# A change to a kernel

A Trainium2 kernel in raw Bass. Each change is traced through the code before it is run; then its result is given, and at the end why.

## The inputs

From the reference program:

~~~python
D_MODEL = 2048
BATCH = 1
SEQ = 256
DEPTH = 2
HEAD_DIM = 128
ATTN_HEADS = 12
ATTN_WIDTH = ATTN_HEADS * HEAD_DIM
DILATION_PATTERNS = ((128, 1), (512, 4), (2048, 16))
ATTN_BLOCK = 128
CONV_WIDTH = 1536
CONV_KERNEL = 3
RET_HEADS = 12
RET_HEAD_DIM = 128
RET_WIDTH = RET_HEADS * RET_HEAD_DIM
RET_CHUNK = 128
ROPE_BASE = 10000.0
NORM_EPS = 1e-6
IN_WIDTHS = (ATTN_WIDTH, ATTN_WIDTH, ATTN_WIDTH, ATTN_WIDTH,
             CONV_WIDTH, CONV_WIDTH, CONV_WIDTH, CONV_WIDTH,
             RET_WIDTH, RET_WIDTH, RET_WIDTH, RET_WIDTH,
             D_MODEL, D_MODEL, D_MODEL)
N_IN = sum(IN_WIDTHS)
kernel_name = "hybrid_dilated_conv_retention_gated_merge"
_drawn_inputs = setup_inputs
def setup_inputs(seed: int = 0) -> dict:
    key = jax.random.key(seed)
    ks = jax.random.split(key, 11)
    f32 = jnp.float32
    x = jax.random.normal(ks[0], (BATCH, SEQ, D_MODEL), f32)
    pre_norm_g = 1.0 + 0.1 * jax.random.normal(ks[1], (DEPTH, D_MODEL), f32)
    post_norm_g = 1.0 + 0.1 * jax.random.normal(ks[2], (DEPTH, D_MODEL), f32)
    w_in = jax.random.normal(ks[3], (DEPTH, D_MODEL, N_IN), f32) * (D_MODEL ** -0.5)
    conv_w = jax.random.normal(ks[4], (DEPTH, CONV_KERNEL, CONV_WIDTH), f32) * (CONV_KERNEL ** -0.5)
    conv_b = 0.02 * jax.random.normal(ks[5], (DEPTH, CONV_WIDTH), f32)
    w_branch_a = jax.random.normal(ks[6], (DEPTH, ATTN_WIDTH, D_MODEL), f32) * (ATTN_WIDTH ** -0.5)
    w_branch_c = jax.random.normal(ks[7], (DEPTH, CONV_WIDTH, D_MODEL), f32) * (CONV_WIDTH ** -0.5)
    w_branch_r = jax.random.normal(ks[8], (DEPTH, RET_WIDTH, D_MODEL), f32) * (RET_WIDTH ** -0.5)
    w_out = jax.random.normal(ks[9], (DEPTH, D_MODEL, D_MODEL), f32) * (D_MODEL ** -0.5)
    return {"x": x, "pre_norm_g": pre_norm_g, "post_norm_g": post_norm_g, "w_in": w_in,
            "conv_w": conv_w, "conv_b": conv_b, "w_branch_a": w_branch_a,
            "w_branch_c": w_branch_c, "w_branch_r": w_branch_r, "w_out": w_out}
def setup_inputs(seed=0):
    import zlib
    import numpy as np
    out = dict(_drawn_inputs(seed))
    spreads = {}
    factors = {'conv_b': 3.398}
    for name, (base, spread) in spreads.items():
        noise = np.random.default_rng([zlib.crc32(name.encode()), seed]).standard_normal(out[name].shape)
        drawn = base * np.exp(spread * noise) if base else spread * noise
        out[name] = __import__('jax').numpy.asarray(drawn.astype(out[name].dtype))
    for name, factor in factors.items():
        out[name] = (out[name] * factor).astype(out[name].dtype)
    return out
~~~

## The kernel

This version passes the check below. Parts that the changes do not touch are left out, as marked.

~~~python
import math
from contextlib import ExitStack
import numpy as np
import concourse.bass as bass
from concourse import mybir
F32 = mybir.dt.float32
F32R = mybir.dt.float32r
ALU = mybir.AluOpType
ACT = mybir.ActivationFunctionType
AX_X = mybir.AxisListType.X
P = 128
DEPTH = 2
D_MODEL = 2048
SEQ = 256
TILES = SEQ // P
WIDTH = 1536
HEADS = WIDTH // P
DILATIONS = ((128, 1), (512, 4), (2048, 16))
ROPE_BASE = 10000.0
EPS = 1e-6
COLS = 512
HPB = COLS // P
GROUPS = WIDTH // COLS
OUT_BLOCKS = D_MODEL // COLS
KT = D_MODEL // P
KT_MIX = WIDTH // P
CHUNK = 4
HALF = 2
RAW_SLOTS = 4
SPLIT_SLOTS = 4
SIDE_BANKS = 4
MIXERS = ("attention", "conv", "retention")
SECTION = {"attention": {"q": 0, "k": 1, "v": 2, "z": 3},
           "conv": {"u": 4, "b": 5, "c": 6, "z": 7},
           "retention": {"q": 8, "k": 9, "v": 10, "z": 11}}
ROLES = {"attention": "vqkz", "conv": "ucbz", "retention": "vqkz"}
GATES_AT = 12 * GROUPS
STEPS = {"attention": TILES + TILES + HPB + HPB + HPB // 2 + TILES,
         "conv": TILES + TILES,
         "retention": TILES + TILES + HPB + HPB // 2 + TILES}
X_STEPS = TILES * KT // HPB
MERGE_STEPS = TILES * OUT_BLOCKS
CONST_PARTS = (("ident", P), ("log_count", 3 * P), ("causal", 3 * P), ("cos", TILES * 64),
               ("sin", TILES * 64), ("neg_sin", TILES * 64), ("gamma_q", TILES * HEADS),
               ("gamma_v", TILES * HEADS))
CONST_AT, CONST_COLS = {}, 0
# ... lines 47 to 49 left out
PARAM_COLS = KT + 4 * KT_MIX
def layer_blocks():
    blocks = []
    for b, mixer in enumerate(MIXERS):
# ... lines 54 to 64 left out
BLOCKS = layer_blocks()
NBLOCKS = len(BLOCKS)
FIRST_HALF = [0]
for _b in BLOCKS:
    FIRST_HALF.append(FIRST_HALF[-1] + _b[2] // HALF)
HALVES = FIRST_HALF[-1]
CHUNKS = HALVES * HALF // CHUNK
BLOCK_OF = [n for n, _b in enumerate(BLOCKS) for _ in range(_b[2] // HALF)]
PER_BLOCK_GROUP = len(ROLES["attention"])
MIXER_BLOCKS = PER_BLOCK_GROUP * GROUPS + 2 * OUT_BLOCKS
AHEAD = SPLIT_SLOTS
def split_before(j):
    return [0] if j == 0 else [2 * j - 1, 2 * j]
X_HALVES = 2 * OUT_BLOCKS - 1
EARLY = SPLIT_SLOTS
LAST = NBLOCKS - 1
X_ORDER = ((0, 0), (0, 1), (1, 0), (1, 1), (0, 2), (1, 2), (0, 3), (1, 3))
XT_PARTS = ((0, 2), (2, 4), (4, 8), (8, 12), (12, 16))
def first_block(mixer, g):
    return MIXER_BLOCKS * MIXERS.index(mixer) + PER_BLOCK_GROUP * g
def step0(mixer, g):
    before = X_STEPS
    for m in MIXERS[:MIXERS.index(mixer)]:
        before += GROUPS * STEPS[m]
    return before + g * STEPS[mixer]
MERGE_STEP0 = step0("retention", GROUPS)
SIDE_STEPS = MERGE_STEP0 + MERGE_STEPS
assert NBLOCKS % 2 == 0 and SIDE_STEPS % SIDE_BANKS == 0
assert HALVES % SPLIT_SLOTS == 0 and CHUNKS % RAW_SLOTS == 0
B = KT // HALF
def due(table, offset=0):
    out = {}
    for mixer, whats in table.items():
        for g in range(GROUPS):
            for what, at in whats:
                out.setdefault(FIRST_HALF[first_block(mixer, g)] + at + offset, []).append((what, mixer, g))
    return out
PE_DUE = due({
    "attention": [("q", 2 * B + 3), ("k", 3 * B + 2), ("scores", 3 * B + 4), ("probs", 4 * B + 2),
                  ("values", 4 * B + 4), ("out", 4 * B + 6)],
    "conv": [("prod", 2 * B + 2), ("out", 4 * B + 2)],
    "retention": [("q", 2 * B + 3), ("k", 3 * B + 3), ("scores", 3 * B + 5), ("values", 4 * B + 1),
                  ("out", 4 * B + 6)]})
ACT_DUE = due({
    "attention": [("q", 2 * B + 3), ("k", 3 * B + 2), ("exp", 3 * B + 5), ("probs", 4 * B + 2),
                  ("out", 4 * B + 6)],
    "conv": [("prod", 2 * B + 2), ("out", 4 * B + 2)],
    "retention": [("q", 2 * B + 3), ("k", 3 * B + 3), ("square", 4 * B + 1), ("out", 4 * B + 6)]}, AHEAD)
DVE_DUE = due({
    "attention": [("scores", 3 * B + 4), ("sums", 4 * B + 1), ("values", 4 * B + 4), ("out", 4 * B + 6)],
    "conv": [("conv0", 2 * B + 3), ("conv1", 2 * B + 4), ("conv2", 2 * B + 5), ("gate", 4 * B),
             ("out", 4 * B + 2)],
    "retention": [("scores", 3 * B + 5), ("values", 4 * B + 1), ("norm", 4 * B + 2),
                  ("gate", 4 * B + 3), ("out", 4 * B + 6)]}, AHEAD)
EVICT_DUE = {FIRST_HALF[n + 1] - 1 + AHEAD: n for n in range(NBLOCKS - 1)}
SQUARES_FROM = B
EVICT_DUE[SQUARES_FROM + OUT_BLOCKS + 2] = EVICT_DUE.pop(FIRST_HALF[1] - 1 + AHEAD)
MERGE_BLOCK0 = first_block("retention", GROUPS) + OUT_BLOCKS
MERGE_DUE = {FIRST_HALF[MERGE_BLOCK0 + j + 1] + 2: j for j in range(OUT_BLOCKS)}
MERGE_DRAIN_DUE = {h + AHEAD: j for h, j in MERGE_DUE.items()}
RESIDUAL_DUE = FIRST_HALF[MERGE_BLOCK0 + OUT_BLOCKS] + AHEAD + 1
def build(nc, x, xT, w_in, w_attention, w_conv, w_retention, w_out, post_g, params, consts, out):
# ... lines 127 to 135 left out
    with ExitStack() as ctx:
        def sb(name, shape, dt=F32):
            return ctx.enter_context(nc.sbuf_tensor(name, shape, dt))
        def sem(name):
            return ctx.enter_context(nc.semaphore(name))
# ... lines 141 to 151 left out
        q_sb = sb("q_sb", [P, TILES, COLS])
        k_sb = sb("k_sb", [P, TILES, COLS])
        z_sb = sb("z_sb", [P, TILES, COLS])
        qT = sb("qT", [P, HPB, SEQ])
        kT = sb("kT", [P, HPB, SEQ])
        prodT = sb("prodT", [P, HPB, 2 + SEQ])
        probs = sb("probs", [P, HPB, 3 * P])
# ... lines 159 to 163 left out
        ps = [ctx.enter_context(nc.psum_tensor(f"ps{i}", [P, COLS], F32)) for i in range(8)]
        def const(name):
            a, b = CONST_AT[name]
            return cst[:, a:b]
# ... lines 168 to 172 left out
        def pre_gain(l, k):
            return par_all[:, l * PARAM_COLS + k:l * PARAM_COLS + k + 1]
        def tap(l, i, ch):
            at = l * PARAM_COLS + KT + i * KT_MIX + ch
            return par_all[:, at:at + 1]
        def conv_bias(l, ch):
            return tap(l, 3, ch)
# ... lines 180 to 185 left out
        work2 = work[:, 0:2 * COLS].rearrange("p (s c) -> p s c", s=2)
# ... lines 187 to 193 left out
        drained = [sem(f"drained{i}") for i in range(SIDE_BANKS)]
# ... lines 195 to 201 left out
        tables_in = sem("tables_in")
# ... lines 203 to 217 left out
        inv_ready = sem("inv_ready")
        conv_steps = sem("conv_steps")
        conv_gated = sem("conv_gated")
        conv_trail = sem("conv_trail")
        o_squared = sem("o_squared")
        o_ssq_ready = sem("o_ssq_ready")
        o_mean = sem("o_mean")
        o_rstd_ready = sem("o_rstd_ready")
        ret_gated = sem("ret_gated")
        out_lead = sem("out_lead")
# ... lines 228 to 235 left out
        def chunk_landed(l, i):
            return raw_in[i % RAW_SLOTS], l * (16 * CHUNKS // RAW_SLOTS) + 16 * (i // RAW_SLOTS + 1)
        def done_half(l, h):
            return half_done, l * HALVES + (SPLIT_SLOTS + h + 1)
        def done_block(l, n):
            return done_half(l, FIRST_HALF[n + 1] - 1)
        def moved_out(l, n):
            return evicted[n % 2], l * (TILES * NBLOCKS // 2) + TILES * (n // 2 + 2)
        def bank_free(l, n):
            return evicted[n % 2], l * (TILES * NBLOCKS // 2) + TILES * (n // 2 + 1)
        def step_no(l, m):
            return l * SIDE_STEPS + m - X_STEPS
        def step_ready(l, m):
            return side_ready, step_no(l, m) + 1
        def step_drained(l, m):
            return drained[m % SIDE_BANKS], step_no(l, m) // SIDE_BANKS + 2
        def side_bank_free(l, m):
            return drained[m % SIDE_BANKS], step_no(l, m) // SIDE_BANKS + 1
        def x_no(t, j):
            return X_ORDER.index((t, j))
        def x_added(l, t, j):
            return x_new[j], (l - 1) * TILES + t + 1
        def y_in_place(l, t, j):
            n = LAST - OUT_BLOCKS + 1 + j
            return evicted[n % 2], l * (TILES * NBLOCKS // 2) + TILES * (n // 2 + 1) + t + 1
        def count(semaphore, per_layer):
            return lambda l, n: (semaphore, l * per_layer + n)
        group_no = {(m, g): GROUPS * i + g for i, m in enumerate(MIXERS) for g in range(GROUPS)}
        sig_tiles = count(sig_ready, TILES * 3 * GROUPS)
        rotated_tiles = count(rotated, 2 * TILES * GROUPS)
        lead_steps = count(out_lead, TILES * 3 * GROUPS + MERGE_STEPS)
        merged_tiles = count(merged_ready, 2 * TILES * OUT_BLOCKS)
        def lead_no(mixer, g, t):
            return TILES * group_no[mixer, g] + t + 1
        def merge_lead_no(j, t):
            return TILES * 3 * GROUPS + TILES * j + t + 1
        def bank(n, t):
            return ps[2 * (n % 2) + t]
        def side(m):
            return ps[4 + m % SIDE_BANKS]
        def tok(t):
            return slice(t * P, (t + 1) * P)
        def head(h):
            return slice(h * P, (h + 1) * P)
        def heads4(ap):
            return ap.rearrange("p (h c) -> p h c", h=HPB)
        block = ctx.enter_context(nc.Block())
        @block.sync
        def _(sp):
            def xT_load(part):
                a, b = XT_PARTS[part]
                sp.dma_start(xT_sb[:, a:b, :], xT[:, a:b, :]).then_inc(xT_in[part], 16)
            def raw_load(l, name, tiles, col, c, a, b, i, done):
                sp.dma_start(
                    raw[:, i % RAW_SLOTS, a * COLS:b * COLS].rearrange("p (k n) -> p k n", k=b - a),
                    weights[name][:, l * tiles + c * CHUNK + a:l * tiles + c * CHUNK + b, col:col + COLS],
                ).then_inc(done, 16)
            for l in range(DEPTH):
                for n, (name, col, tiles, _what) in enumerate(BLOCKS):
# ... lines 295 to 319 left out
        def _(pool):
            def wait(semaphore, value):
                pool.wait_ge(semaphore, value)
                pool.sem_inc(pool_passed, 1)
            def rstd(src, mean_sem, mean_value, dst, width, n):
                pool.tensor_scalar(dst, src, 1.0 / width, EPS, ALU.mult, ALU.add).then_inc(mean_sem, 1)
                pool.wait_ge(mean_sem, mean_value)
                return pool.tensor_tensor(dst, dst, exponent[:, 0:n], ALU.pow)
# ... lines 328 to 334 left out
            for l in range(DEPTH):
# ... lines 336 to 342 left out
                for g in range(GROUPS):
                    wait(o_ssq_ready, l * GROUPS + (g + 1))
                    rstd(o_ssq, o_mean, l * GROUPS + (g + 1), o_rstd, P, 8).then_inc(o_rstd_ready, 1)
                for t in range(TILES):
                    wait(y_sum_ready, TILES * l + t + 1)
# ... lines 348 to 351 left out
        def _(pe):
            def transposes(l, m, sources):
                pe.wait_ge(*side_bank_free(l, m))
                for i, s in enumerate(sources):
                    last = pe.transpose(side(m)[:, head(i)], s, ident)
                last.then_inc(side_ready, 1)
            def side_steps(l, what, mixer, g):
                m = step0(mixer, g)
                n0 = first_block(mixer, g)
                if what in ("q", "k"):
                    i = "qk".index(what)
                    pe.wait_ge(tables_in, 16)
                    if mixer == "attention":
                        pe.wait_ge(*moved_out(l, n0 + 1 + i))
                    else:
                        pe.wait_ge(*rotated_tiles(l, TILES * (2 * g + i + 1)))
                    src = (q_sb, k_sb)[i]
                    for t in range(TILES):
                        transposes(l, m + TILES * i + t, [src[:, t, head(h)] for h in range(HPB)])
                elif what == "prod":
                    pe.wait_ge(*moved_out(l, n0 + 1))
                    for t in range(TILES):
                        transposes(l, m + t, [q_sb[:, t, head(h)] for h in range(HPB)])
                elif what == "scores":
                    for i in range(2 * TILES):
                        pe.wait_ge(*step_drained(l, m + i))
                    for h in range(HPB):
                        s = m + 2 * TILES + h
                        pe.wait_ge(*side_bank_free(l, s))
                        if mixer == "attention":
                            pe.matmul(side(s)[:, 0:P], qT[:, h, 0:P], kT[:, h, 0:P], start=True, stop=True)
# ... lines 383 to 386 left out
                            pe.matmul(side(s)[:, SEQ:3 * P], kT[:, h, P:SEQ], qT[:, h, P:SEQ],
                                      start=True, stop=True).then_inc(side_ready, 1)
                elif what == "probs":
                    for h in range(HPB):
                        s = m + 2 * TILES + HPB + h
                        pe.wait_ge(exp_ready, l * (HPB * GROUPS) + (HPB * g + h + 1))
                        pe.wait_ge(*side_bank_free(l, s))
                        for i in range(3):
                            last = pe.transpose(side(s)[:, head(i)], probs[:, h, head(i)], ident)
                        last.then_inc(side_ready, 1)
                elif what == "values":
                    pe.wait_ge(*moved_out(l, n0))
                    s0 = m + STEPS[mixer] - TILES - HPB // 2
                    for i in range(HPB):
                        pe.wait_ge(*step_drained(l, s0 - HPB + i))
                    for i in range(HPB // 2):
                        pe.wait_ge(*side_bank_free(l, s0 + i))
                        for hh in range(2):
                            h = 2 * i + hh
# ... lines 406 to 409 left out
                            last = pe.matmul(o[:, P:2 * P], probsT[:, h, 2 * P:3 * P], v_sb[:, 1, head(h)],
                                             start=False, stop=True)
                        last.then_inc(side_ready, 1)
                elif what == "out":
                    s0 = m + STEPS[mixer] - TILES
                    if mixer == "attention":
                        for i in range(HPB // 2):
                            pe.wait_ge(*step_drained(l, s0 - HPB // 2 + i))
                    elif mixer == "conv":
                        pe.wait_ge(conv_gated, l * (TILES * GROUPS) + TILES * (g + 1))
                    else:
                        pe.wait_ge(ret_gated, l * GROUPS + (g + 1))
                    for t in range(TILES):
                        transposes(l, s0 + t, [z_sb[:, t, head(h)] for h in range(HPB)])
            def wait_stationary(l, n, k, tiles):
                kind, mixer, _role, j = BLOCKS[n][3]
                if n == 0 and l == 0:
                    pe.wait_ge(xT_trail, k + 1)
                elif n == 0 and k % HPB == 0:
                    for t in tiles:
                        pe.wait_ge(*step_drained(l, x_no(t, k // HPB)))
                elif kind == "branch" and j == 0 and k == 0:
                    if mixer == "conv":
                        pe.wait_ge(conv_trail, l * (TILES * GROUPS) + TILES * GROUPS)
                    else:
                        s = step0(mixer, GROUPS - 1) + STEPS[mixer] - TILES
                        for t in range(TILES):
                            pe.wait_ge(*step_drained(l, s + t))
                elif kind == "out" and j == 0 and k % HPB == 0:
                    for t in range(TILES):
                        pe.wait_ge(*step_drained(l, MERGE_STEP0 + TILES * (k // HPB) + t))
            def multiply(l, h, tiles=(0, 1)):
                n = BLOCK_OF[h]
# ... lines 443 to 470 left out
            def x_step(l, t, j):
                pe.wait_ge(*x_added(l, t, j))
                transposes(l, x_no(t, j), [gates[:, t, head(HPB * j + i)] for i in range(HPB)])
# ... lines 474 to 508 left out
        def _(act):
            def split_lead(l, h):
                i = h * HALF // CHUNK
                part = (h * HALF % CHUNK) * COLS
                if part == 0 or (l == 0 and h == 1):
                    act.wait_ge(*chunk_landed(l, i))
                act.wait_ge(half_done, l * HALVES + (h + 1))
                act.activation(w_lead[:, h % SPLIT_SLOTS, :], raw[:, i % RAW_SLOTS, part:part + HALF * COLS],
                               ACT.Copy).then_inc(lead_ready, 1)
# ... lines 518 to 546 left out
            def square_y(l, n, t):
                j = BLOCKS[n][3][3]
                act.activation(z_sb[:, t, :], bank(n, t)[:, :], ACT.Square, scale=D_MODEL ** -0.5,
                               accum_out=y_ssq[t][:, j:j + 1]).then_inc(y_squared, 1)
            def lead_of_step(l, s, dst):
                act.wait_ge(*step_ready(l, s))
                act.activation(dst, heads4(side(s)[:, :]), ACT.Copy).then_inc(out_lead, 1)
            def side_work(l, what, mixer, g):
                m = step0(mixer, g)
                if what in ("q", "k", "prod"):
                    i = 1 if what == "k" else 0
                    for t in range(TILES):
                        s = m + TILES * i + t
                        dst = prodT[:, :, 2 + t * P:2 + (t + 1) * P] if what == "prod" else (qT, kT)[i][:, :, tok(t)]
                        act.wait_ge(*step_ready(l, s))
                        act.activation(dst, heads4(side(s)[:, :]), ACT.Copy).then_inc(drained[s % SIDE_BANKS], 1)
                elif what == "exp":
                    act.wait_ge(neg_max_ready, l * GROUPS + (g + 1))
                    for h in range(HPB):
                        for t, cols in ((0, slice(0, P)), (1, slice(P, 3 * P))):
                            c = TILES * h + t
                            last = act.activation(probs[:, h, cols], probs[:, h, cols], ACT.Exp,
                                                  bias=neg_max[:, c:c + 1], accum_out=row_sum[:, c:c + 1])
                        last.then_inc(exp_ready, 1)
                elif what == "probs":
                    for h in range(HPB):
                        s = m + 2 * TILES + HPB + h
                        act.wait_ge(*step_ready(l, s))
                        act.activation(probsT[:, h, :], side(s)[:, 0:3 * P], ACT.Copy).then_inc(drained[s % SIDE_BANKS], 1)
                elif what == "square":
                    s0 = m + STEPS[mixer] - TILES - HPB // 2
                    for i in range(HPB // 2):
                        act.wait_ge(*step_drained(l, s0 + i))
                    act.activation(q_sb[:, :, :].rearrange("p a c -> p (a c)"),
                                   ret_o.rearrange("p h t e -> p (h t e)"), ACT.Square).then_inc(o_squared, 1)
                elif what == "out":
                    s0 = m + STEPS[mixer] - TILES
                    for t in range(TILES):
                        dst = oT_lead[:, HPB * g:HPB * (g + 1), tok(t)]
                        if mixer == "conv":
                            act.wait_ge(*step_drained(l, s0 + t))
                            act.activation(dst, heads4(work2[:, t, :]), ACT.Copy).then_inc(out_lead, 1)
                        else:
                            lead_of_step(l, s0 + t, dst)
            def x_lead_of(l, t, j):
                m = x_no(t, j)
                act.wait_ge(*step_ready(l, m))
                for i in range(HPB):
                    k = HPB * j + i
                    last = act.activation(hT_lead[:, k, tok(t)], side(m)[:, head(i)], ACT.Copy,
                                          scale=pre_gain(l, k))
                last.then_inc(x_lead, 1)
            def xT_lead_of(k):
                for part, (a, _b) in enumerate(XT_PARTS):
                    if k == a:
                        act.wait_ge(xT_in[part], 16)
                act.activation(hT_lead[:, k, :], xT_sb[:, k, :], ACT.Copy,
                               scale=pre_gain(0, k)).then_inc(xT_lead, 1)
# ... lines 605 to 682 left out
        def _(dve):
            def split_trail(l, h):
                i = h * HALF // CHUNK
                part = (h * HALF % CHUNK) * COLS
                s = h % SPLIT_SLOTS
                dve.wait_ge(lead_ready, l * HALVES + (h + 1))
                dve.tensor_tensor(w_trail[:, s, :], raw[:, i % RAW_SLOTS, part:part + HALF * COLS],
                                  w_lead[:, s, :].bitcast(F32), ALU.subtract).then_inc(trail_ready, 1)
# ... lines 691 to 697 left out
                        dve.wait_ge(*rotated_tiles(l, TILES * (2 * g + "qk".index(role)) + t))
# ... lines 699 to 755 left out
            def gain_y(l, n, t):
                j = BLOCKS[n][3][3]
                cols = slice(COLS * j, COLS * (j + 1))
                dve.tensor_tensor(merged[:, t, cols], bank(n, t)[:, :], post_gain[:, cols],
                                  ALU.mult).then_inc(evicted[n % 2], 1)
            def mean_y(l, t):
                dve.wait_ge(y_squared, l * (TILES * OUT_BLOCKS) + TILES * (OUT_BLOCKS - 1) + t + 1)
                dve.tensor_reduce(y_sum[:, t:t + 1], y_ssq[t], AX_X, ALU.add).then_inc(y_sum_ready, 1)
            def trail_of_step(l, s, lead_count, lead, dst):
                dve.wait_ge(*lead_steps(l, lead_count))
                dve.tensor_tensor(dst, heads4(side(s)[:, :]), lead.bitcast(F32),
                                  ALU.subtract).then_inc(drained[s % SIDE_BANKS], 1)
            def side_work(l, what, mixer, g):
                m = step0(mixer, g)
                n0 = first_block(mixer, g)
                if what == "scores":
                    for h in range(HPB):
                        s = m + 2 * TILES + h
                        dve.wait_ge(*step_ready(l, s))
                        if mixer == "attention":
                            dve.scalar_tensor_tensor(probs[:, h, :], side(s)[:, 0:3 * P], P ** -0.5,
                                                     const("log_count"), ALU.mult, ALU.add).then_inc(drained[s % SIDE_BANKS], 1)
                        else:
                            dve.tensor_tensor(probsT[:, h, :], side(s)[:, 0:3 * P], const("causal"),
                                              ALU.mult).then_inc(drained[s % SIDE_BANKS], 1)
                    if mixer == "attention":
                        for h in range(HPB):
                            dve.wait_ge(*step_drained(l, m + 2 * TILES + h))
                            dve.tensor_reduce(neg_max[:, TILES * h:TILES * h + 1], probs[:, h, 0:P], AX_X,
                                              ALU.max, negate=True)
                            last = dve.tensor_reduce(neg_max[:, TILES * h + 1:TILES * h + 2],
                                                     probs[:, h, P:3 * P], AX_X, ALU.max, negate=True)
                        last.then_inc(neg_max_ready, 1)
                elif what == "sums":
                    dve.wait_ge(exp_ready, l * (HPB * GROUPS) + HPB * (g + 1))
                    dve.reciprocal(row_inv, row_sum).then_inc(inv_ready, 1)
                elif what == "values" and mixer == "attention":
                    s0 = m + STEPS[mixer] - TILES - HPB // 2
                    dve.wait_ge(inv_ready, l * GROUPS + (g + 1))
                    dve.wait_ge(*moved_out(l, n0 + 3))
                    for i in range(HPB // 2):
                        dve.wait_ge(*step_ready(l, s0 + i))
                        for hh in range(2):
                            for t in range(TILES):
                                h = 2 * i + hh
                                last = dve.scalar_tensor_tensor(
                                    z_sb[:, t, head(h)], side(s0 + i)[:, head(2 * hh + t)],
                                    row_inv[:, TILES * h + t:TILES * h + t + 1], z_sb[:, t, head(h)],
                                    ALU.mult, ALU.mult)
                        last.then_inc(drained[(s0 + i) % SIDE_BANKS], 1)
                elif what == "values":
                    s0 = m + STEPS[mixer] - TILES - HPB // 2
                    for i in range(HPB // 2):
                        h = HPB * g + 2 * i
                        gq = gamma_q[:, h:h + 2, :].unsqueeze(3).to_broadcast((P, 2, TILES, P))
                        dve.wait_ge(*step_ready(l, s0 + i))
                        dve.tensor_tensor(ret_o[:, 2 * i:2 * i + 2, :, :],
                                          side(s0 + i)[:, :].rearrange("p (h t e) -> p h t e", h=2, t=TILES), gq,
                                          ALU.mult).then_inc(drained[(s0 + i) % SIDE_BANKS], 1)
                elif what == "norm":
                    dve.wait_ge(o_squared, l * GROUPS + (g + 1))
                    dve.tensor_reduce(o_ssq, q_sb[:, :, :].rearrange("p a (b e) -> p (a b) e", e=P), AX_X,
                                      ALU.add).then_inc(o_ssq_ready, 1)
                elif what == "gate" and mixer == "retention":
                    dve.wait_ge(o_rstd_ready, l * GROUPS + (g + 1))
                    dve.wait_ge(*moved_out(l, n0 + 3))
                    for h in range(HPB):
                        for t in range(TILES):
                            last = dve.scalar_tensor_tensor(
                                z_sb[:, t, head(h)], ret_o[:, h, t, :],
                                o_rstd[:, TILES * h + t:TILES * h + t + 1], z_sb[:, t, head(h)],
                                ALU.mult, ALU.mult)
                    last.then_inc(ret_gated, 1)
                elif what == "gate":
                    dve.wait_ge(*moved_out(l, n0 + 2))
                    dve.wait_ge(*moved_out(l, n0 + 3))
                    for t in range(TILES):
                        dve.tensor_tensor(z_sb[:, t, :], z_sb[:, t, :], k_sb[:, t, :],
                                          ALU.mult).then_inc(conv_gated, 1)
                elif what in ("conv0", "conv1", "conv2"):
                    i = int(what[-1])
                    if i == 0:
                        for t in range(TILES):
                            dve.wait_ge(*step_drained(l, m + t))
                    for c in range(HPB):
                        ch = HPB * g + c
                        src = prodT[:, c, 2 - i:2 - i + SEQ]
                        w = tap(l, 2 - i, ch)
                        if i == 0:
                            dve.tensor_scalar(kT[:, c, :], src, w, conv_bias(l, ch), ALU.mult,
                                              ALU.add).then_inc(conv_steps, 1)
                        else:
                            dve.wait_ge(conv_steps, l * (3 * HPB * GROUPS) + (HPB * (3 * g + i - 1) + c + 1))
                            dve.scalar_tensor_tensor(kT[:, c, :], src, w, kT[:, c, :], ALU.mult,
                                                     ALU.add).then_inc(conv_steps, 1)
                elif what == "out":
                    s0 = m + STEPS[mixer] - TILES
                    for t in range(TILES):
                        s = s0 + t
                        if mixer == "conv":
                            dve.wait_ge(*step_ready(l, s))
                            if t == 0:
                                dve.wait_ge(conv_steps, l * (3 * HPB * GROUPS) + 3 * HPB * (g + 1))
                            dve.tensor_tensor(heads4(work2[:, t, :]), heads4(side(s)[:, :]), kT[:, :, tok(t)],
                                              ALU.mult).then_inc(drained[s % SIDE_BANKS], 1)
                    for t in range(TILES):
                        lead = oT_lead[:, HPB * g:HPB * (g + 1), tok(t)]
                        dst = oT_trail[:, HPB * g:HPB * (g + 1), tok(t)]
                        if mixer == "conv":
                            dve.wait_ge(*lead_steps(l, lead_no(mixer, g, t)))
                            dve.tensor_tensor(dst, heads4(work2[:, t, :]), lead.bitcast(F32),
                                              ALU.subtract).then_inc(conv_trail, 1)
                        else:
                            trail_of_step(l, s0 + t, lead_no(mixer, g, t), lead, dst)
            def x_trail_of(l, t, j):
                m = x_no(t, j)
                dve.wait_ge(x_lead, (l - 1) * X_STEPS + (m + 1))
                for i in range(HPB):
                    k = HPB * j + i
                    last = dve.scalar_tensor_tensor(hT_trail[:, k, tok(t)], side(m)[:, head(i)],
                                                    pre_gain(l, k), hT_lead[:, k, tok(t)].bitcast(F32),
                                                    ALU.mult, ALU.subtract)
                last.then_inc(drained[m % SIDE_BANKS], 1)
            dve.sem_inc(trail_ready, 2 * RAW_SLOTS)
            dve.sem_inc(half_done, SPLIT_SLOTS)
# ... lines 881 to 886 left out
            def xT_trail_of(k):
                dve.wait_ge(xT_lead, k + 1)
                dve.scalar_tensor_tensor(hT_trail[:, k, :], xT_sb[:, k, :], pre_gain(0, k),
                                         hT_lead[:, k, :].bitcast(F32), ALU.mult, ALU.subtract).then_inc(xT_trail, 1)
            def add_y(l, t, j):
                cols = slice(COLS * j, COLS * (j + 1))
                dve.wait_ge(y_rstd_ready, TILES * l + t + 1)
                dve.wait_ge(residual_in[j], 16 * (l + 2))
                dve.wait_ge(*y_in_place(l, t, j))
                dve.scalar_tensor_tensor(gates[:, t, cols], merged[:, t, cols], y_rstd[:, t:t + 1],
                                         gates[:, t, cols], ALU.mult, ALU.add).then_inc(x_new[j], 1)
# ... lines 898 to 984 left out
def kernel(x, pre_norm_g, post_norm_g, w_in, conv_w, conv_b, w_branch_a, w_branch_c, w_branch_r, w_out):
    import concourse.bacc as bacc
    from concourse.bass_utils import run_bass_kernel_spmd
    def by_channel(a):
        a = np.asarray(a)
        return a.reshape(DEPTH, -1, P).transpose(2, 0, 1)
# ... lines 991 to 1001 left out
    aps = [nc.dram_tensor(k, v.shape, mybir.dt.from_np(v.dtype), kind="ExternalInput").ap()
           for k, v in arrays.items()]
    out = nc.dram_tensor("out", (SEQ, D_MODEL), F32, kind="ExternalOutput").ap()
# ... lines 1005 to 1008 left out
~~~

## The check

Each version is built for the chip and then run in the instruction-level simulator with its race detector on. The run must end, and the outputs must be finite and agree with the reference within bounds. A version can fail by a data race, a semaphore race, a deadlock, NaN or inf, wrong values, a read of memory that it has not written, or a refusal by the build. The simulator fills memory that was never written with NaN and refuses most reads of bytes that still belong to an earlier tile.

## Change 1, to the kernel above

~~~diff
--- before.py
+++ after.py
@@ -35,9 +35,9 @@
            "retention": {"q": 8, "k": 9, "v": 10, "z": 11}}
 ROLES = {"attention": "vqkz", "conv": "ucbz", "retention": "vqkz"}
 GATES_AT = 12 * GROUPS
-STEPS = {"attention": TILES + TILES + HPB + HPB + HPB // 2 + TILES,
-         "conv": TILES + TILES,
-         "retention": TILES + TILES + HPB + HPB // 2 + TILES}
+STEPS = {"attention": HPB + HPB + HPB // 2,
+         "conv": 0,
+         "retention": HPB + HPB // 2}
 X_STEPS = TILES * KT // HPB
 MERGE_STEPS = TILES * OUT_BLOCKS
 CONST_PARTS = (("ident", P), ("log_count", 3 * P), ("causal", 3 * P), ("cos", TILES * 64),
@@ -92,6 +92,9 @@
 assert NBLOCKS % 2 == 0 and SIDE_STEPS % SIDE_BANKS == 0
 assert HALVES % SPLIT_SLOTS == 0 and CHUNKS % RAW_SLOTS == 0
 B = KT // HALF
+SQ = 32
+QUADS = P // SQ
+TURNS = ((0, 3), (3, 6), (6, 9), (9, 12), (12, 14), (14, 16))
 def due(table, offset=0):
     out = {}
     for mixer, whats in table.items():
@@ -99,23 +102,23 @@
             for what, at in whats:
                 out.setdefault(FIRST_HALF[first_block(mixer, g)] + at + offset, []).append((what, mixer, g))
     return out
+def pieces(what, at):
+    return [(what + str(i), at + i) for i in range(len(TURNS))]
 PE_DUE = due({
-    "attention": [("q", 2 * B + 3), ("k", 3 * B + 2), ("scores", 3 * B + 4), ("probs", 4 * B + 2),
-                  ("values", 4 * B + 4), ("out", 4 * B + 6)],
-    "conv": [("prod", 2 * B + 2), ("out", 4 * B + 2)],
-    "retention": [("q", 2 * B + 3), ("k", 3 * B + 3), ("scores", 3 * B + 5), ("values", 4 * B + 1),
-                  ("out", 4 * B + 6)]})
+    "attention": [("scores", 3 * B + 6), ("probs", 4 * B + 4), ("values", 4 * B + 6)],
+    "conv": [],
+    "retention": [("scores", 3 * B + 6), ("values", 4 * B + 2)]})
 ACT_DUE = due({
-    "attention": [("q", 2 * B + 3), ("k", 3 * B + 2), ("exp", 3 * B + 5), ("probs", 4 * B + 2),
-                  ("out", 4 * B + 6)],
-    "conv": [("prod", 2 * B + 2), ("out", 4 * B + 2)],
-    "retention": [("q", 2 * B + 3), ("k", 3 * B + 3), ("square", 4 * B + 1), ("out", 4 * B + 6)]}, AHEAD)
+    "attention": [("exp", 3 * B + 7), ("probs", 4 * B + 4), ("out", 5 * B + 4)],
+    "conv": [("out", 4 * B + 6)],
+    "retention": [("square", 4 * B + 2), ("out", 5 * B + 2)]}, AHEAD)
 DVE_DUE = due({
-    "attention": [("scores", 3 * B + 4), ("sums", 4 * B + 1), ("values", 4 * B + 4), ("out", 4 * B + 6)],
-    "conv": [("conv0", 2 * B + 3), ("conv1", 2 * B + 4), ("conv2", 2 * B + 5), ("gate", 4 * B),
-             ("out", 4 * B + 2)],
-    "retention": [("scores", 3 * B + 5), ("values", 4 * B + 1), ("norm", 4 * B + 2),
-                  ("gate", 4 * B + 3), ("out", 4 * B + 6)]}, AHEAD)
+    "attention": pieces("q", 2 * B) + pieces("k", 3 * B) + [("scores", 3 * B + 6), ("sums", 4 * B + 3),
+                 ("values", 4 * B + 6)] + pieces("z", 4 * B + 7) + [("out", 5 * B + 5)],
+    "conv": pieces("prod", 2 * B) + [("conv0", 2 * B + 6), ("conv1", 2 * B + 7), ("conv2", 3 * B),
+             ("gate", 4 * B)] + pieces("z", 4 * B + 1) + [("product", 4 * B + 6), ("out", 4 * B + 7)],
+    "retention": pieces("q", 2 * B) + pieces("k", 3 * B) + [("scores", 3 * B + 6), ("values", 4 * B + 2),
+                  ("norm", 4 * B + 3), ("gate", 4 * B + 4)] + pieces("z", 4 * B + 5) + [("out", 5 * B + 3)]}, AHEAD)
 EVICT_DUE = {FIRST_HALF[n + 1] - 1 + AHEAD: n for n in range(NBLOCKS - 1)}
 SQUARES_FROM = B
 EVICT_DUE[SQUARES_FROM + OUT_BLOCKS + 2] = EVICT_DUE.pop(FIRST_HALF[1] - 1 + AHEAD)
@@ -218,7 +221,12 @@
         inv_ready = sem("inv_ready")
         conv_steps = sem("conv_steps")
         conv_gated = sem("conv_gated")
-        conv_trail = sem("conv_trail")
+        out_trail = sem("out_trail")
+        conv_product = sem("conv_product")
+        q_turned = sem("q_turned")
+        k_turned = sem("k_turned")
+        prod_turned = sem("prod_turned")
+        z_turned = sem("z_turned")
         o_squared = sem("o_squared")
         o_ssq_ready = sem("o_ssq_ready")
         o_mean = sem("o_mean")
@@ -265,6 +273,13 @@
         rotated_tiles = count(rotated, 2 * TILES * GROUPS)
         lead_steps = count(out_lead, TILES * 3 * GROUPS + MERGE_STEPS)
         merged_tiles = count(merged_ready, 2 * TILES * OUT_BLOCKS)
+        def turned(l, what, mixer, g):
+            if what == "prod":
+                return prod_turned, len(TURNS) * (l * GROUPS + g + 1)
+            if what == "z":
+                return z_turned, len(TURNS) * (l * 3 * GROUPS + group_no[mixer, g] + 1)
+            i = GROUPS * (mixer == "retention") + g
+            return {"q": q_turned, "k": k_turned}[what], len(TURNS) * (l * 2 * GROUPS + i + 1)
         def lead_no(mixer, g, t):
             return TILES * group_no[mixer, g] + t + 1
         def merge_lead_no(j, t):
@@ -277,6 +292,8 @@
             return slice(t * P, (t + 1) * P)
         def head(h):
             return slice(h * P, (h + 1) * P)
+        def out_source(mixer, t):
+            return heads4(work2[:, t, :]) if mixer == "conv" else qT[:, :, tok(t)]
         def heads4(ap):
             return ap.rearrange("p (h c) -> p h c", h=HPB)
         block = ctx.enter_context(nc.Block())
@@ -358,25 +375,11 @@
             def side_steps(l, what, mixer, g):
                 m = step0(mixer, g)
                 n0 = first_block(mixer, g)
-                if what in ("q", "k"):
-                    i = "qk".index(what)
-                    pe.wait_ge(tables_in, 16)
-                    if mixer == "attention":
-                        pe.wait_ge(*moved_out(l, n0 + 1 + i))
-                    else:
-                        pe.wait_ge(*rotated_tiles(l, TILES * (2 * g + i + 1)))
-                    src = (q_sb, k_sb)[i]
-                    for t in range(TILES):
-                        transposes(l, m + TILES * i + t, [src[:, t, head(h)] for h in range(HPB)])
-                elif what == "prod":
-                    pe.wait_ge(*moved_out(l, n0 + 1))
-                    for t in range(TILES):
-                        transposes(l, m + t, [q_sb[:, t, head(h)] for h in range(HPB)])
-                elif what == "scores":
-                    for i in range(2 * TILES):
-                        pe.wait_ge(*step_drained(l, m + i))
+                if what == "scores":
+                    pe.wait_ge(*turned(l, "q", mixer, g))
+                    pe.wait_ge(*turned(l, "k", mixer, g))
                     for h in range(HPB):
-                        s = m + 2 * TILES + h
+                        s = m + h
                         pe.wait_ge(*side_bank_free(l, s))
                         if mixer == "attention":
                             pe.matmul(side(s)[:, 0:P], qT[:, h, 0:P], kT[:, h, 0:P], start=True, stop=True)
@@ -387,8 +390,9 @@
                             pe.matmul(side(s)[:, SEQ:3 * P], kT[:, h, P:SEQ], qT[:, h, P:SEQ],
                                       start=True, stop=True).then_inc(side_ready, 1)
                 elif what == "probs":
+                    pe.wait_ge(tables_in, 16)
                     for h in range(HPB):
-                        s = m + 2 * TILES + HPB + h
+                        s = m + HPB + h
                         pe.wait_ge(exp_ready, l * (HPB * GROUPS) + (HPB * g + h + 1))
                         pe.wait_ge(*side_bank_free(l, s))
                         for i in range(3):
@@ -396,7 +400,7 @@
                         last.then_inc(side_ready, 1)
                 elif what == "values":
                     pe.wait_ge(*moved_out(l, n0))
-                    s0 = m + STEPS[mixer] - TILES - HPB // 2
+                    s0 = m + STEPS[mixer] - HPB // 2
                     for i in range(HPB):
                         pe.wait_ge(*step_drained(l, s0 - HPB + i))
                     for i in range(HPB // 2):
@@ -410,17 +414,6 @@
                             last = pe.matmul(o[:, P:2 * P], probsT[:, h, 2 * P:3 * P], v_sb[:, 1, head(h)],
                                              start=False, stop=True)
                         last.then_inc(side_ready, 1)
-                elif what == "out":
-                    s0 = m + STEPS[mixer] - TILES
-                    if mixer == "attention":
-                        for i in range(HPB // 2):
-                            pe.wait_ge(*step_drained(l, s0 - HPB // 2 + i))
-                    elif mixer == "conv":
-                        pe.wait_ge(conv_gated, l * (TILES * GROUPS) + TILES * (g + 1))
-                    else:
-                        pe.wait_ge(ret_gated, l * GROUPS + (g + 1))
-                    for t in range(TILES):
-                        transposes(l, s0 + t, [z_sb[:, t, head(h)] for h in range(HPB)])
             def wait_stationary(l, n, k, tiles):
                 kind, mixer, _role, j = BLOCKS[n][3]
                 if n == 0 and l == 0:
@@ -429,12 +422,8 @@
                     for t in tiles:
                         pe.wait_ge(*step_drained(l, x_no(t, k // HPB)))
                 elif kind == "branch" and j == 0 and k == 0:
-                    if mixer == "conv":
-                        pe.wait_ge(conv_trail, l * (TILES * GROUPS) + TILES * GROUPS)
-                    else:
-                        s = step0(mixer, GROUPS - 1) + STEPS[mixer] - TILES
-                        for t in range(TILES):
-                            pe.wait_ge(*step_drained(l, s + t))
+                    done = TILES * GROUPS * (MIXERS.index(mixer) + 1)
+                    pe.wait_ge(out_trail, l * (TILES * GROUPS * len(MIXERS)) + done)
                 elif kind == "out" and j == 0 and k % HPB == 0:
                     for t in range(TILES):
                         pe.wait_ge(*step_drained(l, MERGE_STEP0 + TILES * (k // HPB) + t))
@@ -553,14 +542,7 @@
                 act.activation(dst, heads4(side(s)[:, :]), ACT.Copy).then_inc(out_lead, 1)
             def side_work(l, what, mixer, g):
                 m = step0(mixer, g)
-                if what in ("q", "k", "prod"):
-                    i = 1 if what == "k" else 0
-                    for t in range(TILES):
-                        s = m + TILES * i + t
-                        dst = prodT[:, :, 2 + t * P:2 + (t + 1) * P] if what == "prod" else (qT, kT)[i][:, :, tok(t)]
-                        act.wait_ge(*step_ready(l, s))
-                        act.activation(dst, heads4(side(s)[:, :]), ACT.Copy).then_inc(drained[s % SIDE_BANKS], 1)
-                elif what == "exp":
+                if what == "exp":
                     act.wait_ge(neg_max_ready, l * GROUPS + (g + 1))
                     for h in range(HPB):
                         for t, cols in ((0, slice(0, P)), (1, slice(P, 3 * P))):
@@ -570,24 +552,23 @@
                         last.then_inc(exp_ready, 1)
                 elif what == "probs":
                     for h in range(HPB):
-                        s = m + 2 * TILES + HPB + h
+                        s = m + HPB + h
                         act.wait_ge(*step_ready(l, s))
                         act.activation(probsT[:, h, :], side(s)[:, 0:3 * P], ACT.Copy).then_inc(drained[s % SIDE_BANKS], 1)
                 elif what == "square":
-                    s0 = m + STEPS[mixer] - TILES - HPB // 2
+                    s0 = m + STEPS[mixer] - HPB // 2
                     for i in range(HPB // 2):
                         act.wait_ge(*step_drained(l, s0 + i))
                     act.activation(q_sb[:, :, :].rearrange("p a c -> p (a c)"),
                                    ret_o.rearrange("p h t e -> p (h t e)"), ACT.Square).then_inc(o_squared, 1)
                 elif what == "out":
-                    s0 = m + STEPS[mixer] - TILES
+                    if mixer != "conv":
+                        act.wait_ge(*turned(l, "z", mixer, g))
                     for t in range(TILES):
                         dst = oT_lead[:, HPB * g:HPB * (g + 1), tok(t)]
                         if mixer == "conv":
-                            act.wait_ge(*step_drained(l, s0 + t))
-                            act.activation(dst, heads4(work2[:, t, :]), ACT.Copy).then_inc(out_lead, 1)
-                        else:
-                            lead_of_step(l, s0 + t, dst)
+                            act.wait_ge(conv_product, l * (TILES * GROUPS) + TILES * g + t + 1)
+                        act.activation(dst, out_source(mixer, t), ACT.Copy).then_inc(out_lead, 1)
             def x_lead_of(l, t, j):
                 m = x_no(t, j)
                 act.wait_ge(*step_ready(l, m))
@@ -768,9 +749,11 @@
             def side_work(l, what, mixer, g):
                 m = step0(mixer, g)
                 n0 = first_block(mixer, g)
-                if what == "scores":
+                if what[:-1] in ("q", "k", "prod", "z"):
+                    turn(l, what[:-1], mixer, g, int(what[-1]))
+                elif what == "scores":
                     for h in range(HPB):
-                        s = m + 2 * TILES + h
+                        s = m + h
                         dve.wait_ge(*step_ready(l, s))
                         if mixer == "attention":
                             dve.scalar_tensor_tensor(probs[:, h, :], side(s)[:, 0:3 * P], P ** -0.5,
@@ -780,7 +763,7 @@
                                               ALU.mult).then_inc(drained[s % SIDE_BANKS], 1)
                     if mixer == "attention":
                         for h in range(HPB):
-                            dve.wait_ge(*step_drained(l, m + 2 * TILES + h))
+                            dve.wait_ge(*step_drained(l, m + h))
                             dve.tensor_reduce(neg_max[:, TILES * h:TILES * h + 1], probs[:, h, 0:P], AX_X,
                                               ALU.max, negate=True)
                             last = dve.tensor_reduce(neg_max[:, TILES * h + 1:TILES * h + 2],
@@ -790,7 +773,7 @@
                     dve.wait_ge(exp_ready, l * (HPB * GROUPS) + HPB * (g + 1))
                     dve.reciprocal(row_inv, row_sum).then_inc(inv_ready, 1)
                 elif what == "values" and mixer == "attention":
-                    s0 = m + STEPS[mixer] - TILES - HPB // 2
+                    s0 = m + STEPS[mixer] - HPB // 2
                     dve.wait_ge(inv_ready, l * GROUPS + (g + 1))
                     dve.wait_ge(*moved_out(l, n0 + 3))
                     for i in range(HPB // 2):
@@ -804,7 +787,7 @@
                                     ALU.mult, ALU.mult)
                         last.then_inc(drained[(s0 + i) % SIDE_BANKS], 1)
                 elif what == "values":
-                    s0 = m + STEPS[mixer] - TILES - HPB // 2
+                    s0 = m + STEPS[mixer] - HPB // 2
                     for i in range(HPB // 2):
                         h = HPB * g + 2 * i
                         gq = gamma_q[:, h:h + 2, :].unsqueeze(3).to_broadcast((P, 2, TILES, P))
@@ -835,8 +818,7 @@
                 elif what in ("conv0", "conv1", "conv2"):
                     i = int(what[-1])
                     if i == 0:
-                        for t in range(TILES):
-                            dve.wait_ge(*step_drained(l, m + t))
+                        dve.wait_ge(*turned(l, "prod", mixer, g))
                     for c in range(HPB):
                         ch = HPB * g + c
                         src = prodT[:, c, 2 - i:2 - i + SEQ]
@@ -848,25 +830,48 @@
                             dve.wait_ge(conv_steps, l * (3 * HPB * GROUPS) + (HPB * (3 * g + i - 1) + c + 1))
                             dve.scalar_tensor_tensor(kT[:, c, :], src, w, kT[:, c, :], ALU.mult,
                                                      ALU.add).then_inc(conv_steps, 1)
+                elif what == "product":
+                    dve.wait_ge(*turned(l, "z", mixer, g))
+                    dve.wait_ge(conv_steps, l * (3 * HPB * GROUPS) + 3 * HPB * (g + 1))
+                    for t in range(TILES):
+                        dve.tensor_tensor(heads4(work2[:, t, :]), qT[:, :, tok(t)], kT[:, :, tok(t)],
+                                          ALU.mult).then_inc(conv_product, 1)
                 elif what == "out":
-                    s0 = m + STEPS[mixer] - TILES
-                    for t in range(TILES):
-                        s = s0 + t
-                        if mixer == "conv":
-                            dve.wait_ge(*step_ready(l, s))
-                            if t == 0:
-                                dve.wait_ge(conv_steps, l * (3 * HPB * GROUPS) + 3 * HPB * (g + 1))
-                            dve.tensor_tensor(heads4(work2[:, t, :]), heads4(side(s)[:, :]), kT[:, :, tok(t)],
-                                              ALU.mult).then_inc(drained[s % SIDE_BANKS], 1)
                     for t in range(TILES):
                         lead = oT_lead[:, HPB * g:HPB * (g + 1), tok(t)]
                         dst = oT_trail[:, HPB * g:HPB * (g + 1), tok(t)]
-                        if mixer == "conv":
-                            dve.wait_ge(*lead_steps(l, lead_no(mixer, g, t)))
-                            dve.tensor_tensor(dst, heads4(work2[:, t, :]), lead.bitcast(F32),
-                                              ALU.subtract).then_inc(conv_trail, 1)
-                        else:
-                            trail_of_step(l, s0 + t, lead_no(mixer, g, t), lead, dst)
+                        dve.wait_ge(*lead_steps(l, lead_no(mixer, g, t)))
+                        dve.tensor_tensor(dst, out_source(mixer, t), lead.bitcast(F32),
+                                          ALU.subtract).then_inc(out_trail, 1)
+            def turn(l, what, mixer, g, piece):
+                n0 = first_block(mixer, g)
+                src = {"q": q_sb, "k": k_sb, "prod": q_sb, "z": z_sb}[what]
+                if what == "prod":
+                    dst, done = prodT[:, :, 2:], prod_turned
+                else:
+                    dst, done = {"q": (qT, q_turned), "k": (kT, k_turned), "z": (qT, z_turned)}[what]
+                if piece == 0:
+                    before = l * 3 * GROUPS + group_no[mixer, g]
+                    if before > 0:
+                        dve.wait_ge(out_trail, TILES * before)
+                    if what == "z" and mixer == "attention":
+                        for i in range(HPB // 2):
+                            dve.wait_ge(*step_drained(l, step0(mixer, g) + STEPS[mixer] - HPB // 2 + i))
+                    elif what == "z" and mixer == "conv":
+                        dve.wait_ge(conv_gated, l * (TILES * GROUPS) + TILES * (g + 1))
+                    elif what == "z":
+                        dve.wait_ge(ret_gated, l * GROUPS + (g + 1))
+                    elif mixer == "retention":
+                        dve.wait_ge(*rotated_tiles(l, TILES * (2 * g + "qk".index(what) + 1)))
+                    else:
+                        dve.wait_ge(*moved_out(l, n0 + 1 + (what == "k")))
+                a, b = TURNS[piece]
+                for n in range(a, b):
+                    i, j = n // QUADS, n % QUADS
+                    rows = src[SQ * i:SQ * (i + 1), :, :].rearrange("p t (h x) -> p t h x", h=HPB)
+                    turned_to = dst[SQ * j:SQ * (j + 1), :, :].rearrange("p h (t x) -> p t h x", t=TILES)
+                    last = dve.transpose(turned_to[:, :, :, SQ * i:SQ * (i + 1)], rows[:, :, :, SQ * j:SQ * (j + 1)])
+                last.then_inc(done, 1)
             def x_trail_of(l, t, j):
                 m = x_no(t, j)
                 dve.wait_ge(x_lead, (l - 1) * X_STEPS + (m + 1))
~~~

### Trace

1. The hunks in diff order.
   - `STEPS` becomes 10, 0 and 6.
   - `SQ`, `QUADS`, `TURNS` and `pieces` are added, and the three due tables are rewritten.
   - `conv_trail` is replaced by `out_trail`. `conv_product` and four turn semaphores are added, with `turned` and `out_source`.
   - PE loses its q, k, prod and out transposes. `pe.wait_ge(tables_in, 16)` moves from q/k to probs. `wait_stationary` uses `out_trail`.
   - ACT loses its q/k/prod copies, and its out step reads `qT` or `work2`.
   - DVE gains `turn` and `product`, and its out step increments `out_trail`.

2. Side steps. `X_STEPS` is 8, attention starts at 8, 18 and 28, and retention at 38, 44 and 50. Merge starts at 56 and `SIDE_STEPS` is 64, a multiple of 4. Step 8 has `step_no` 0, so bank 0 must reach 1 to be free and 2 when drained, as before. At l=1, m=0 the number is 56, the next value in sequence. The arithmetic agrees.

3. Does PE issue steps in rising order? Attention group 0 has scores at half 30 (steps 8..11), probs at 36 (12..15) and values at 38 (16, 17). Group 1 scores come at 62 (18..21). Retention runs scores at 30 and values at 34 within a group. Step 12 reuses the bank of step 8, drained by the DVE scores; step 16 reuses that of 12, drained by ACT probs. The order holds.

4. Can PE scores deadlock with the turns? Piece k5 is due at 3B+5+4 = 33 on DVE. A split at 33 needs `half_done` for half 29, and PE waits for k5 at half 30. ACT exp, at index 35, follows DVE scores at 34. PE values at 38 need ACT probs at index 40, which needs half 36. Each producer can be reached.

5. Can the branch wait deadlock? Attention out on DVE is at 5B+5+4 = 49, which needs half 45 done. The old PE out work at 4B+6 had to precede the branch wait, and `MERGE_BLOCK0` lies `OUT_BLOCKS` past the groups. That points to four gate blocks first, so the branch starts at half 64. `layer_blocks` is partly left out; the printed constants fit this. The count is 6, 12, 18 per layer, matching two increments for each of nine groups.

6. Geometry of `turn`. For n=0, i=j=0. For n=7, i=1 and j=3: source partitions 32..63, columns 96..127 of each head, go to destination partitions 96..127, token columns 32..63. n=15 is the last block. The pieces cover 3+3+3+3+2+2 = 16 blocks. Both views have shape [32, 2, 4, 32]. The Trainium skill's VectorE page gives DVE transpose as independent 32×32 blocks in SBUF, and placing block (i,j) at (j,i) completes the 128×128 transpose. For prod, the slice `prodT[:, :, 2:]` leaves a head step of 258 and 256 columns, in bounds.

7. Dispatch. `what[:-1]` sends `z5` to `turn`, while `conv0` gives `conv`, `scores` gives `score` and `product` gives `produc`. None collides. `z5` and conv `product` share index 4B+6, and `z5` was appended first.

8. Is `qT` overwritten too early? The z turn in attention waits for both values steps, which PE performs after scores. Retention waits `ret_gated`, behind its values. ACT reads `qT` for the lead after `turned(l, "z", ...)`; DVE out waits for that lead, and the next q turn waits `out_trail` for all previous groups. Group 1 of attention waits for 2, and layer 1 group 0 waits for 18. The overwrite is ordered.

9. Are sources ready, and not rewritten? Attention q waits `moved_out`, retention q waits `rotated_tiles`, conv z waits `conv_gated`. Later pieces follow piece 0 on the same queue. The next group's `q_sb` and `k_sb` evictions come after this group's ACT out, which waits for the later z turn or conv product. Retention ACT square writes `q_sb` only after values drained, behind `q_turned`. V matmuls at half 38 precede completion of the next v block at half 39. These close.

10. `work2` now holds the conv product from 4B+6 to 4B+7. DVE out shares its index with the eviction of the following block, FIRST_HALF[5]-1. Whether that eviction touches `work` is in left-out lines of `evict`; nothing printed shows it.

11. The waits removed with q/k. Formerly `pe.wait_ge(tables_in, 16)` ran before the first attention q transpose. The scores then waited for those steps to drain, and DVE waited `step_ready`. Thus the first DVE read of `const("log_count")` was behind the table load through PE.
    Now the chain in layer 0, group 0 is: q and k turns, waiting only `moved_out`; PE scores, waiting `q_turned` and `k_turned`; then DVE
    `dve.scalar_tensor_tensor(probs[:, h, :], side(s)[:, 0:3 * P], P ** -0.5, const("log_count"), ...)`.
    The sole printed `tables_in` wait is in probs, at PE half 36, after exp, after `neg_max_ready`, hence after this DVE read at index 34.

12. Could another printed wait cover it? `turn` never waits `tables_in`, DVE scores waits only `step_ready`, and the matmuls use no constant. `const` returns a slice of `cst`, and the old PE wait guarded `ident` from the same parts table. The DMA page of the Trainium skill makes the completion semaphore the ordering an author has; elapsed time is no substitute. The load of `cst` and the DVE setup lines after `dve.sem_inc(half_done, SPLIT_SLOTS)` are left out, so a separate DVE wait there cannot be excluded. On the printed lines the DMA write and the DVE read have no order.

13. Weighing. Step counts, transposes, buffer reuse and progress close. What stands out is the lost transitive order between the table DMA and the first `log_count` read; it is met in the first attention group, before any value could differ. The forecast is a data race on `cst`, with real doubt because DVE setup lines are left out. The work buffer question of step 10 ranks below it.

Verdict before the run: it fails with a data race (chance of passing: 42 in 100).

### Result

The version passed the check. It also gave the right result on a Trainium2 chip.

## Why change 1 passed

A near version failed with a data race:

~~~text
RaceCondition: Single-core race (core 0)
WRITE(qT) without proper synchronization with prior op READ(qT) which is DVE instruction #140, but this WRITE is only synchronized with DVE instructions through #138.
Prior Instruction I-18408 : DVE TensorTensor wait:S[out_lead]>=1 out=[dt.float32r@oT_trail_set:[[3072, 128], [256, 4], [1, 128]]] in=[dt.float32@qT_set:[[1024, 128], [256, 4], [1, 128]], dt.float32@oT_lead_set:[[3072, 128], [256, 4], [1, 128]]] op=AluOpType.subtract  update:S[out_trail]++1
Current Instruction I-18418 : DVE StreamTranspose wait:S[evicted1]>=8 out=[dt.float32@qT_set:[[1024, 32], [128, 2], [256, 4], [1, 32]]] in=[dt.float32@q_sb_set:[[1024, 32], [128, 8], [1, 32]]] 
~~~

From that version to this one:

~~~diff
--- before.py
+++ after.py
@@ -852,4 +852,7 @@
                     dst, done = {"q": (qT, q_turned), "k": (kT, k_turned), "z": (qT, z_turned)}[what]
                 if piece == 0:
+                    before = l * 3 * GROUPS + group_no[mixer, g]
+                    if before > 0:
+                        dve.wait_ge(out_trail, TILES * before)
                     if what == "z" and mixer == "attention":
                         for i in range(HPB // 2):
~~~

The riskiest place is the reuse of `qT`. DVE `out` now reads it through `out_source(mixer, t)`, and a later group's `turn` writes it. The keeping line is `dve.wait_ge(out_trail, TILES * before)`, on piece 0. Each `out` trip increments `out_trail`, so attention group 1 waits for 2, both reads of group 0; layer 1 group 0 waits for 2 × 9 = 18.

The near version lacks exactly these lines. Its message names I-18408, waiting `out_lead` >= 1: `lead_no` for attention group 0, t = 0. It also names I-18418, writing `qT` after `evicted1` >= 8. `moved_out` gives 8 in that semaphore for n = 5, which is the q source of group 1. The read stands earlier on the same DVE queue, yet the detector counts DVE as synchronized only through #138, not #140. The deciding rule comes from the message: queue position does not order this write after the read; a wait or an explicit drain must. The VectorE page measures a stale same-engine read-after-write; it gives no measurement of this write-after-read, and no chip run of the near version is shown.

The wait also covers ACT's reads of `qT`: each trail follows its lead.

The trace in hindsight. The forecast was wrong. Steps 11 to 13 turned the moved `pe.wait_ge(tables_in, 16)` into a race on `const("log_count")`. Step 11 rightly showed that the old read was ordered through PE, but the forecast assumed, without proof, that DVE had no other order behind the table load. The PE wait now stands in `probs`, before the loop of transposes that use `ident`, PE's own table operand. The loss of the path through PE does not by itself show that DVE has none; step 12 itself conceded the order could not be excluded, so the point should have stayed open and not outranked the closed steps. The pass shows the read is ordered in this version; which line does it is not printed.

Step 8 found the real risk and closed it with the right counts, 2 and 18, though without quoting the line. Step 13 rightly counted it, as buffer reuse, among the parts that close.

In step 5, half 64 is relative to attention group 2. In absolute terms that group's DVE `out` is at index 64 + 49 = 113, needing half 109, and sixteen blocks of 8 halves end before half 128.

To carry over. When a change moves a buffer's last read and next write onto the same VectorE queue, look for a semaphore wait covering every such read, and check its count for the second group and the second layer. A wait moved on one engine proves a fault on another only if the other engine's order ran through it and no other wait, in left-out lines included, gives the same order.
